# A change to a kernel

A Trainium2 kernel in Tile. Each change is traced through the code before it is run; then its result is given, and at the end why.

## The inputs

From the reference program:

~~~python
D_MODEL = 1024
BATCH = 1
SEQ = 512
DEPTH = 1
MEM_LEN = 256
EPS = 1e-6
GDN_HEADS = 4
GDN_DK = 128
GDN_DV = 128
GDN_CONV = 4
GDN_CHUNK = 64
QK_A = GDN_HEADS * GDN_DK
V_A = GDN_HEADS * GDN_DV
QKV_A = 2 * QK_A + V_A
CONV_CH = 512
CONV_K = 31
XA_HEADS = 4
XA_DH = 128
XA_W = XA_HEADS * XA_DH
N_BRANCH = 3
FFN_DIM = 2816
FFN_CONV = 3
IN_DIM = QKV_A + GDN_HEADS + GDN_HEADS + V_A + 2 * CONV_CH + XA_W + N_BRANCH * D_MODEL
kernel_name = "hybrid_gdn_conformer_xattn_block"
_drawn_inputs = setup_inputs
def setup_inputs(seed: int = 0) -> dict:
    key = jax.random.key(seed)
    ks = jax.random.split(key, 32)
    f32 = jnp.float32
    L = DEPTH
    def nrm(k, shape, fan_in):
        return jax.random.normal(k, shape, f32) * (fan_in ** -0.5)
    def gain(k, shape):
        return 1.0 + 0.02 * jax.random.normal(k, shape, f32)
    def bias(k, shape):
        return 0.02 * jax.random.normal(k, shape, f32)
    dt = jnp.exp(jax.random.uniform(ks[5], (L, GDN_HEADS), f32, math.log(1e-3), math.log(1e-1)))
    return {
        'x': jax.random.normal(ks[0], (BATCH, SEQ, D_MODEL), f32),
        'mem': jax.random.normal(ks[1], (BATCH, MEM_LEN, D_MODEL), f32),
        'norm_mix': gain(ks[2], (L, D_MODEL)),
        'w_in': nrm(ks[3], (L, D_MODEL, IN_DIM), D_MODEL),
        'gdn_conv_w': nrm(ks[4], (L, GDN_CONV, QKV_A), GDN_CONV),
        'gdn_dt_bias': dt + jnp.log(-jnp.expm1(-dt)),
        'gdn_a_log': jnp.log(jax.random.uniform(ks[6], (L, GDN_HEADS), f32, 1.0, 16.0)),
        'gdn_norm': gain(ks[7], (L, GDN_DV)),
        'w_gdn_out': nrm(ks[8], (L, V_A, D_MODEL), V_A),
        'cc_glu_b': bias(ks[9], (L, 2 * CONV_CH)),
        'cc_dw_w': nrm(ks[10], (L, CONV_K, CONV_CH), CONV_K),
        'cc_dw_b': bias(ks[11], (L, CONV_CH)),
        'cc_ln_w': gain(ks[12], (L, CONV_CH)),
        'cc_ln_b': bias(ks[13], (L, CONV_CH)),
        'w_cc_out': nrm(ks[14], (L, CONV_CH, D_MODEL), CONV_CH),
        'mem_norm': gain(ks[15], (L, D_MODEL)),
        'w_mem_kv': nrm(ks[16], (L, D_MODEL, 2 * XA_W), D_MODEL),
        'w_xa_out': nrm(ks[17], (L, XA_W, D_MODEL), XA_W),
        'gate_b': bias(ks[18], (L, N_BRANCH * D_MODEL)),
        'w_o': nrm(ks[19], (L, D_MODEL, D_MODEL), D_MODEL),
        'norm_ffn': gain(ks[20], (L, D_MODEL)),
        'w_up': nrm(ks[21], (L, D_MODEL, 2 * FFN_DIM), D_MODEL),
        'ffn_dw_w': nrm(ks[22], (L, FFN_CONV, FFN_DIM), FFN_CONV),
        'ffn_dw_b': bias(ks[23], (L, FFN_DIM)),
        'w_down': nrm(ks[24], (L, FFN_DIM, D_MODEL), FFN_DIM),
        'norm_final': gain(ks[25], (D_MODEL,)),
    }
def setup_inputs(seed=0):
    import zlib
    import numpy as np
    out = dict(_drawn_inputs(seed))
    spreads = {}
    factors = {'norm_mix': 4.114,
     'gdn_norm': 8.0,
     'cc_glu_b': 32.901,
     'cc_dw_b': 23.786,
     'cc_ln_w': 58.944,
     'cc_ln_b': 64.0,
     'mem_norm': 8.0,
     'gate_b': 8.0,
     'norm_ffn': 13.792,
     'ffn_dw_b': 19.186,
     'norm_final': 7.821}
    for name, (base, spread) in spreads.items():
        noise = np.random.default_rng([zlib.crc32(name.encode()), seed]).standard_normal(out[name].shape)
        drawn = base * np.exp(spread * noise) if base else spread * noise
        out[name] = __import__('jax').numpy.asarray(drawn.astype(out[name].dtype))
    for name, factor in factors.items():
        out[name] = (out[name] * factor).astype(out[name].dtype)
    return out
~~~

## The kernel

This version passes the check below.

~~~python
from collections import deque
from contextlib import ExitStack
import numpy as np
import concourse.bass as bass
import concourse.tile as tile
from concourse import mybir
from concourse._compat import with_exitstack
F32 = mybir.dt.float32
F32R = mybir.dt.float32r
AF = mybir.ActivationFunctionType
ALU = mybir.AluOpType
AX = mybir.AxisListType
P = 128
S = 512
LAG = 2
POOLC = (5, 6)
POOLX = (2, 5)
XQ = 3
XV = 4
KA = 1
PM = 6
PX = 11
PX2 = 2
WARM = 10
NSLOT = 72
D = 1024
KD = D // P
M = 256
H = 4
NT = S // P
F = 2816
NJ = F // P
EPS = 1e-6
SCALE = 128.0 ** -0.5
NEG = -1e30
_VEC = [("nmix", KD), ("nmem", KD), ("gconv", 12 * 4), ("gnorm", 1), ("glub", 8), ("dww", 4 * 31), ("dwb", 4),
        ("lnw", 4), ("lnb", 4), ("gateb", 24), ("nffn", KD), ("fdw", NJ * 3), ("fdb", NJ), ("nfin", KD),
        ("dt", H), ("alog", H), ("wab", KD * 8)]
VOFF, _o = {}, 0
for _n, _w in _VEC:
    VOFF[_n] = (_o, _w)
    _o += _w
NVEC = _o
_CM = [("ident", P), ("cum", P), ("suf", P), ("one", P), ("mid", P), ("neg", P), ("blk", P), ("par", 64), ("sel8", 8), ("sel4", 4), ("fold", 8)]
COFF, _o = {}, 0
for _n, _w in _CM:
    COFF[_n] = (_o, _w)
    _o += _w
NCM = _o
@with_exitstack
def hybrid_kernel(ctx: ExitStack, tc: tile.TileContext, xT, memT, wall, vecs, cms, yT):
    nc = tc.nc
    PS = bass.MemoryType.PSUM
    const = ctx.enter_context(tc.tile_pool(name="const", bufs=1))
    tp = ctx.enter_context(tc.tile_pool(name="tp", bufs=1))
    wraw = ctx.enter_context(tc.tile_pool(name="wraw", bufs=4))
    wsp = ctx.enter_context(tc.tile_pool(name="wsp", bufs=4))
    cp = ctx.enter_context(tc.tile_pool(name="cp", bufs=1))
    dp = ctx.enter_context(tc.tile_pool(name="dp", bufs=1, space=bass.MemoryType.DRAM))
    psm = ctx.enter_context(tc.tile_pool(name="psm", bufs=3, space=PS))
    psg = ctx.enter_context(tc.tile_pool(name="psg", bufs=4, space=PS))
    pss = ctx.enter_context(tc.tile_pool(name="pss", bufs=1, space=PS))
    ctx.enter_context(tc.manual_schedule(engines={mybir.EngineType.PE, mybir.EngineType.SP}))
    uid = [0]
    def nm(p):
        uid[0] += 1
        return f"{p}{uid[0]}"
    slots = deque(range(NSLOT))
    owner = {}
    low = [99]
    def T(shape=(P, S), dt=F32, n="t"):
        i = slots.popleft()
        low[0] = min(low[0], len(slots))
        t = tp.tile(list(shape), dt, name=nm(n), tag=f"slot{i}")
        owner[t.tensor.name] = i
        return t
    def free(*ts):
        for t in ts:
            slots.append(owner.pop(t.tensor.name))
    def C(shape, dt=F32, n="c"):
        return cp.tile(list(shape), dt, name=nm(n))
    def MM():
        return psm.tile([P, S], F32, name=nm("mm"), tag="mm")
    def G(shape=(P, S)):
        return psg.tile(list(shape), F32, name=nm("g"), tag="g")
    def SM(shape):
        return pss.tile(list(shape), F32, name=nm("sm"), tag="sm")
    V, A, G_, PE = nc.vector, nc.scalar, nc.gpsimd, nc.tensor
    def f(t):
        return t.bitcast(F32)
    def sl(t):
        return slice(t * P, (t + 1) * P)
    phases = {}
    def act(ph, out, in_, func, **kw):
        i = A.activation(out, in_, func, **kw)
        for j in phases.get(ph - 1, ()):
            tc.add_manual_dep(i.ins, j.ins.name,
                              mybir.DependencyInfo(mybir.DependencyClass.NoSync, mybir.DependencyReason.DATA),
                              reason="table phase")
        phases.setdefault(ph, []).append(i)
    def MNE(o, i, w):
        V.tensor_scalar(o, i, w, None, op0=ALU.mult)
    def split(src, hi, lo, scale=None, eng=V):
        if scale is None:
            A.copy(hi, src)
            eng.tensor_tensor(lo, src, f(hi), op=ALU.subtract)
        else:
            A.activation(hi, src, AF.Copy, scale=scale)
            V.scalar_tensor_tensor(lo, src, scale, f(hi), op0=ALU.mult, op1=ALU.subtract)
    def run(main, *bgs):
        cnt = [0.0] * len(bgs)
        for _ in main:
            for i, (g, period) in enumerate(bgs):
                cnt[i] += 1
                while cnt[i] >= period:
                    cnt[i] -= period
                    next(g, None)
    def drain(g):
        n = 0
        for _ in g:
            n += 1
        if n: print("drained", n)
    def chain(*gs):
        for g in gs:
            yield from g
    def rr(*gs):
        gs = list(gs)
        while gs:
            for g in list(gs):
                try:
                    next(g)
                    yield
                except StopIteration:
                    gs.remove(g)
    def pause(n):
        for _ in range(n):
            yield
    vec = const.tile([P, NVEC], F32, name="vec")
    cm = const.tile([P, NCM], F32, name="cm")
    mraw = [T((P, 2, M), n="mraw") for _ in range(4)]
    nc.sync.dma_start(vec[:, :2 * KD], vecs[:, :2 * KD])
    def vc(n, i=0, w=1):
        o = VOFF[n][0]
        return vec[:, o + i:o + i + w]
    def cmat(n):
        o, w = COFF[n]
        return cm[:, o:o + w]
    ident = cmat("ident")
    ones = const.tile([P, 1], F32, name="ones")
    V.memset(ones, 1.0)
    mhalf = const.tile([P, 16], F32, name="mhalf")
    G_.memset(mhalf, -0.5)
    warm = T(n="warm")
    V.memset(warm, 1.0)
    act(0, warm[:, :1], ones, AF.Exp)
    ps = G()
    for _ in range(WARM):
        PE.matmul(ps[:, :P], warm[:, P:2 * P], warm[:, :P], start=True, stop=True)
    free(warm)
    chunks = {}
    state = [0]
    AHEAD = 4
    pos = [4 * KD]
    def fetch(upto):
        while state[0] < min(upto, wall.shape[0]):
            c = state[0]
            raw = wraw.tile([P, 8 * P], F32, name=nm("raw"), tag="raw")
            n = 4 * P if c < 2 else 8 * P
            for o in range(0, 8 * P, n):
                nc.sync.dma_start(raw[:, o:o + n], wall[c][:, o:o + n])
            hi = wsp.tile([P, 8 * P], F32R, name=nm("whi"), tag="whi")
            lo = wsp.tile([P, 8 * P], F32R, name=nm("wlo"), tag="wlo")
            for o in range(0, 8 * P, n):
                c_ = slice(o, o + n)
                split(raw[:, c_], hi[:, c_], lo[:, c_], eng=G_ if c in POOLC else V)
            chunks[c] = (hi, lo)
            state[0] += 1
    def wtile(i, n=1):
        fetch(i // 8 + AHEAD)
        hi, lo = chunks[i // 8]
        o = (i % 8) * P
        return hi[:, o:o + n * P], lo[:, o:o + n * P]
    last = [None]
    def proj(ps, xh, xl, at=None):
        n = len(xh)
        for k in range(n):
            hi, lo = wtile(pos[0] if at is None else at + k)
            if at is None:
                pos[0] += 1
            PE.matmul(ps, hi, xh[k], start=(k == 0), stop=False)
            PE.matmul(ps, hi, xl[k], start=False, stop=False)
            last[0] = PE.matmul(ps, lo, xh[k], start=False, stop=(k == n - 1))
            yield
    def paced(ins):
        tc.add_manual_dep(ins.ins, last[0].ins.name,
                          mybir.DependencyInfo(mybir.DependencyClass.NoSync, mybir.DependencyReason.DATA),
                          reason="pace")
    def colsum(ps, sqs, ts):
        for t in ts:
            for i, s in enumerate(sqs):
                PE.matmul(ps[:, t:t + 1], s[:, sl(t)], ones, start=(i == 0), stop=(i == len(sqs) - 1))
    def invroot(dst, src, scale):
        n = dst.shape[1]
        t = C((P, n))
        V.tensor_scalar(t, src, float(scale), EPS, op0=ALU.mult, op1=ALU.add)
        G_.tensor_tensor(dst, t, mhalf[:, :n], op=ALU.pow)
    def bcast(ps, r, nt):
        for t in range(nt):
            PE.matmul(ps[:, sl(t)], r[:, t:t + 1].to_broadcast([P, P]), ident, start=True, stop=True)
    def rows(src, nt, nq, rt):
        hl = C((P, nt, 2 * nq), F32R)
        V.tensor_copy(hl[:, :, :nq], src)
        V.tensor_tensor(hl[:, :, nq:], src, f(hl[:, :, :nq]), op=ALU.subtract)
        yield from pause(1)
        ps = SM((P, S))
        for t in range(nt):
            PE.transpose(ps[:2 * nq, sl(t)], f(hl[:, t]), ident)
        A.copy(rt, ps[:2 * nq, :nt * P])
        yield
    def squares(tiles, add):
        acc = None
        for t in tiles:
            s = T(n="sq")
            A.activation(s, t, AF.Square)
            if acc is not None:
                add.tensor_tensor(s, s, acc, op=ALU.add)
                free(acc)
            acc = s
        return acc
    x = [T(n="x") for _ in range(KD)]
    mn = [T((P, 2, M), n="mn") for _ in range(4)]
    mh = [T((P, 2, M), F32R, n="mh") for _ in range(4)]
    ml = [T((P, 2, M), F32R, n="ml") for _ in range(4)]
    def load_mem(i):
        nc.sync.dma_start(mraw[i], memT[:, 2 * i:2 * i + 2])
        for k in range(2):
            MNE(mn[i][:, k], mraw[i][:, k], vc("nmem", 2 * i + k))
        split(mn[i], mh[i], ml[i])
    load_mem(0)
    fetch(1)
    load_mem(1)
    fetch(2)
    load_mem(2)
    load_mem(3)
    fetch(XV)
    xh = [T(dt=F32R, n="xh") for _ in range(KD)]
    xl = [T(dt=F32R, n="xl") for _ in range(KD)]
    for k in range(KD):
        nc.sync.dma_start(x[k], xT[:, k])
        split(x[k], xh[k], xl[k], vc("nmix", k))
        if k == XQ:
            fetch(5)
    nc.sync.dma_start(cm[:, :P], cms[:, :P])
    fetch(6)
    nc.sync.dma_start(vec[:, 2 * KD:], vecs[:, 2 * KD:])
    nc.sync.dma_start(cm[:, P:], cms[:, P:])
    msq = squares([m.rearrange("p a b -> p (a b)") for m in mraw], G_)
    G_.tensor_tensor(msq[:, :M], msq[:, :M], msq[:, M:], op=ALU.add)
    free(*mraw)
    rm, rx = C((P, 2)), C((P, NT))
    rmb = T((P, M), n="rmb")
    hh, hl = [], []
    def memnorm():
        yield from pause(PM)
        ps = SM((P, 2))
        colsum(ps, [msq], range(2))
        free(msq)
        invroot(rm, ps, 1.0 / D)
        yield from pause(5)
        ps = G((P, M))
        bcast(ps, rm, 2)
        V.tensor_copy(rmb, ps)
        yield
    rxb = T(n="rxb")
    def xnorm():
        xsq = squares(x, V)
        yield from pause(PX)
        ps = SM((P, NT))
        colsum(ps, [xsq], range(NT))
        free(xsq)
        invroot(rx, ps, 1.0 / D)
        yield from pause(PX2)
        ps = G()
        bcast(ps, rx, NT)
        V.tensor_copy(rxb, ps)
        yield
        for k in range(KD):
            t = T(n="h")
            V.scalar_tensor_tensor(t, x[k], vc("nmix", k), rxb, op0=ALU.mult, op1=ALU.mult)
            a, b = T(dt=F32R, n="hh"), T(dt=F32R, n="hl")
            split(t, a, b, eng=G_ if k in POOLX else V)
            free(t, x[k])
            hh.append(a)
            hl.append(b)
            yield
    km = [(T((P, 2, M), F32R, n="kmh"), T((P, 2, M), F32R, n="kml")) for _ in range(2)]
    vm = [(T(dt=F32R, n="vmh"), T(dt=F32R, n="vml")) for _ in range(2)]
    def mem_v():
        vps = [MM(), MM()]
        pos[0] = 4 * KD
        for k in range(KD):
            wh, wl = wtile(4 * k, 4)
            for m in range(2):
                a, b = mh[k // 2][:, k % 2, sl(m)], ml[k // 2][:, k % 2, sl(m)]
                PE.matmul(vps[m], a, wh, start=(k == 0), stop=False)
                PE.matmul(vps[m], a, wl, start=False, stop=False)
                PE.matmul(vps[m], b, wh, start=False, stop=(k == KD - 1))
                yield
        for m in range(2):
            t = T(n="vm")
            A.activation(t, vps[m], AF.Copy, scale=rm[:, m:m + 1])
            split(t, *vm[m], eng=G_)
            free(t)
    def mem_k():
        for h in range(H):
            if h == KA:
                proj_ab()
            ps = MM()
            yield from proj(ps[:, :M], [mh[k // 2][:, k % 2] for k in range(KD)],
                            [ml[k // 2][:, k % 2] for k in range(KD)])
            t = T((P, M), n="km")
            V.tensor_tensor(t, ps[:, :M], rmb, op=ALU.mult)
            split(t, *(a[:, h % 2] for a in km[h // 2]), eng=G_)
            free(t)
        free(rmb, *mn, *mh, *ml)
    wab = [T((P, 4, P), F32R, n="wab") for _ in range(2)]
    for i in range(2):
        wv = vc("wab", 32 * i, 32).rearrange("p (k c) -> p k c", c=8)
        G_.memset(f(wab[i]), 0.0)
        A.copy(wab[i][:, :, :8], wv)
        V.tensor_tensor(wab[i][:, :, 8:16], wv, f(wab[i][:, :, :8]), op=ALU.subtract)
    def C16():
        return C((P, NT, H))
    beta = C16()
    edec = C((P, 3, NT, H))
    eg, ekd, egl = edec[:, 0], edec[:, 1], edec[:, 2]
    dec = [T((P, H, P), n="dec") for _ in range(NT)]
    grow = T((16, S), F32R, n="grow")
    sel8 = const.tile([16, 8], F32R, name="sel8")
    V.tensor_copy(sel8, cmat("sel8")[:16])
    sel4 = const.tile([8, 4], F32R, name="sel4")
    V.tensor_copy(sel4, cmat("sel4")[:8])
    ps_ab = []
    def rep(ap):
        return ap.unsqueeze(1).to_broadcast([P, NT, H])
    def proj_ab():
        ps_ab.append(MM())
        for k in range(KD):
            w = wab[k // 4][:, k % 4]
            PE.matmul(ps_ab[0], w, hh[k], start=(k == 0), stop=False)
            PE.matmul(ps_ab[0], w, hl[k], start=False, stop=(k == KD - 1))
        free(*wab)
    def decay():
        yield from pause(8 * KA)
        abT = T((16, S), n="abT")
        V.tensor_copy(abT, ps_ab[0][:16])
        yield from pause(2)
        ps = SM((P, NT, 8))
        for t in range(NT):
            PE.matmul(ps[:, t], abT[:, sl(t)], cmat("fold")[:16], start=True, stop=True)
        free(abT)
        sa, sb, sc, sd = C16(), C16(), C16(), C16()
        ab = C((P, NT, 8))
        V.tensor_copy(ab, ps)
        ealog = C((P, H))
        act(0, ealog, vc("alog", 0, H), AF.Exp)
        V.tensor_tensor(sa, ab[:, :, :H], rep(vc("dt", 0, H)), op=ALU.add)
        V.scalar_tensor_tensor(sb, sa, -1.0, sa, op0=ALU.mult, op1=ALU.max)
        act(0, sb, sb, AF.Exp, scale=-1.0)
        V.tensor_scalar(sc, sb, 1.0, None, op0=ALU.add)
        V.scalar_tensor_tensor(sb, sc, -1.0, sb, op0=ALU.add, op1=ALU.subtract)
        V.reciprocal(sd, sc)
        V.tensor_tensor(sb, sb, sd, op=ALU.mult)
        act(0, sc, sc, AF.Ln)
        V.tensor_tensor(sc, sc, sb, op=ALU.subtract)
        V.scalar_tensor_tensor(sa, sa, 0.0, sc, op0=ALU.max, op1=ALU.add)
        V.scalar_tensor_tensor(sa, sa, -1.0, rep(ealog), op0=ALU.mult, op1=ALU.mult)
        act(0, beta, ab[:, :, H:], AF.Exp, scale=-1.0)
        V.tensor_scalar(beta, beta, 1.0, None, op0=ALU.add)
        V.reciprocal(beta, beta)
        yield from pause(8)
        ps = SM((P, 4, NT, H))
        for i, n in enumerate(("cum", "suf", "one", "mid")):
            PE.matmul(ps[:, i], cmat(n), sa, start=True, stop=True)
        act(0, edec, ps[:, :3], AF.Exp)
        mg = C((P, NT, 8))
        V.tensor_copy(mg[:, :, :H], ps[:, 3])
        V.tensor_copy(mg[:, :, H:], eg)
        yield from pause(3)
        yield from rows(mg, NT, 8, grow)
        yield from pause(2)
        for h in range(H):
            ps = G()
            PE.matmul(ps, sel8[:, h:h + 1].to_broadcast([16, P]), grow, start=True, stop=True)
            for t in range(NT):
                V.scalar_tensor_tensor(dec[t][:, h], ps[:, sl(t)], mg[:, t, h:h + 1], cmat("neg"),
                                       op0=ALU.subtract, op1=ALU.add)
            yield
        for t in range(NT):
            act(0, dec[t], dec[t], AF.Exp)
    och, ocl = [None] * H, [None] * H
    pps = []
    def scores(hp):
        for t in range(NT):
            ps = G((P, 2, M))
            for i in range(2):
                qh, ql = qc[2 * hp + i]
                kh, kl = km[hp]
                PE.matmul(ps[:, i], qh[:, sl(t)], kh[:, i], start=True, stop=False)
                PE.matmul(ps[:, i], qh[:, sl(t)], kl[:, i], start=False, stop=False)
                PE.matmul(ps[:, i], ql[:, sl(t)], kh[:, i], start=False, stop=True)
            nmx = C((P, 2))
            V.tensor_reduce(nmx, ps, axis=AX.X, op=ALU.max)
            V.tensor_scalar(nmx, nmx, -SCALE, None, op0=ALU.mult)
            e, z = T((P, 2, M), n="e"), C((P, 2))
            for i in range(2):
                act(0, e[:, i], ps[:, i], AF.Exp, scale=SCALE, bias=nmx[:, i:i + 1], accum_out=z[:, i:i + 1])
            V.reciprocal(z, z)
            for i in range(2):
                V.tensor_scalar(e[:, i], e[:, i], z[:, i:i + 1], None, op0=ALU.mult)
            pps.append(e)
            yield
        free(*km[hp], *qc[2 * hp], *qc[2 * hp + 1])
    def mixmem(hp):
        for i in range(2):
            h = 2 * hp + i
            pT = [(T(dt=F32R, n="pTh"), T(dt=F32R, n="pTl")) for _ in range(2)]
            for m in range(2):
                ps = G()
                for t in range(NT):
                    PE.transpose(ps[:, sl(t)], pps[hp * NT + t][:, i, sl(m)], ident)
                split(ps, *pT[m])
                yield
            yield
            ps = G()
            for m in range(2):
                (vh, vl), (ph, pl) = vm[m], pT[m]
                PE.matmul(ps, vh[:, sl(h)], ph, start=(m == 0), stop=False)
                PE.matmul(ps, vh[:, sl(h)], pl, start=False, stop=False)
                PE.matmul(ps, vl[:, sl(h)], ph, start=False, stop=(m == 1))
            och[h], ocl[h] = T(dt=F32R, n="och"), T(dt=F32R, n="ocl")
            split(ps, och[h], ocl[h])
            for a in pT:
                free(*a)
            yield
        free(*pps[hp * NT:(hp + 1) * NT])
        if hp:
            for a in vm:
                free(*a)
    qc = []
    def proj_qc():
        for h in range(H):
            ps = MM()
            yield from proj(ps, xh, xl)
            t = T(n="qc")
            V.tensor_tensor(t, ps, rxb, op=ALU.mult)
            qh, ql = T(dt=F32R, n="qch"), T(dt=F32R, n="qcl")
            split(t, qh, ql, eng=G_)
            free(t)
            qc.append((qh, ql))
        free(*xh, *xl)
    gm, gx = memnorm(), xnorm()
    next(gx)
    run(mem_v(), (gm, 1), (gx, 1))
    run(proj_qc(), (gx, 1))
    drain(gx)
    free(rxb)
    gd = decay()
    run(mem_k(), (gd, 1))
    u, cc = [], []
    def proj_glu(part):
        for c in range(4):
            ps = MM()
            yield from proj(ps, hh, hl)
            t = T(n="u")
            if part == 0:
                A.activation(t, ps, AF.Identity, bias=vc("glub", c))
                u.append(t)
            else:
                act(1, t, ps, AF.Sigmoid, bias=vc("glub", 4 + c))
                V.tensor_tensor(u[c], u[c], t, op=ALU.mult)
                free(t)
    def conv31():
        for c in range(4):
            a = T(n="cc")
            cc.append(a)
            V.tensor_scalar(a, u[c], vc("dww", c * 31 + 30), vc("dwb", c), op0=ALU.mult, op1=ALU.add)
            yield
            for s in range(1, 31):
                paced(V.scalar_tensor_tensor(a[:, s:], u[c][:, :S - s], vc("dww", c * 31 + 30 - s), a[:, s:],
                                             op0=ALU.mult, op1=ALU.add))
                yield
            free(u[c])
    ga = chain(gd, scores(0), scores(1), mixmem(0), mixmem(1))
    run(proj_glu(0), (ga, 1))
    drain(ga)
    run(proj_glu(1))
    def proj_conv(dst, c0):
        for c in range(c0, c0 + 4):
            ps = MM()
            yield from proj(ps, hh, hl)
            t = T(n="qkv")
            A.activation(t, ps, AF.Copy, scale=vc("gconv", c * 4 + 3))
            for s in range(1, 4):
                V.scalar_tensor_tensor(t[:, s:], ps[:, :S - s], vc("gconv", c * 4 + 3 - s), t[:, s:],
                                       op0=ALU.mult, op1=ALU.add)
            act(2, t, t, AF.Silu)
            dst.append(t)
    sz = []
    def proj_z():
        for h in range(H):
            ps = MM()
            yield from proj(ps, hh, hl)
            t = T(n="sz")
            act(2, t, ps, AF.Silu)
            sz.append(t)
    q, k_, v = [], [], []
    rq, rk = C16(), C16()
    kbc, kgc, kdc = C16(), C16(), C16()
    at = [T((P, H, P), n="at") for _ in range(NT)]
    qkm = []
    NB = P // 32
    d_in = dp.tile([NT * H * NB, 32 * P + 32], F32, name="d_in")
    d_out = dp.tile([NT * H * NB, 32, 2, 32], F32, name="d_out")
    tc32 = C((P, NT * H, 2, 32))
    def cb(c16, t):
        return c16[:, t].unsqueeze(2).to_broadcast([P, H, P])
    def l2(r, src):
        ps = SM((P, NT, H))
        for h in range(H):
            s = T(n="sq")
            A.activation(s, src[h], AF.Square)
            for t in range(NT):
                PE.matmul(ps[:, t, h:h + 1], s[:, sl(t)], ones, start=True, stop=True)
            free(s)
            yield
        invroot(r.rearrange("p t h -> p (t h)"), ps.rearrange("p t h -> p (t h)"), 1.0)
    def gdn_k():
        yield from l2(rk, k_)
        V.tensor_tensor(kbc, beta, rk, op=ALU.mult)
        V.tensor_tensor(kgc, kbc, eg, op=ALU.mult)
        V.tensor_tensor(kdc, ekd, rk, op=ALU.mult)
        yield from pause(6)
        krow = T((8, S), F32R, n="krow")
        yield from rows(kbc, NT, H, krow)
        yield from pause(2)
        kb = []
        for h in range(H):
            ps = G()
            PE.matmul(ps, sel4[:, h:h + 1].to_broadcast([8, P]), krow, start=True, stop=True)
            t = T(n="kb")
            V.tensor_tensor(t, k_[h], ps, op=ALU.mult)
            kb.append(t)
            yield
        free(krow)
        wr = d_in.rearrange("(t b) x -> t (b x)", t=NT * H)[:, :P * P].rearrange("t (p i) -> p t i", p=P)
        for t in range(NT):
            G_.tensor_tensor(dec[t], dec[t], cb(rk, t), op=ALU.mult)
            ps = G((P, H, P))
            for h in range(H):
                PE.matmul(ps[:, h], k_[h][:, sl(t)], kb[h][:, sl(t)], start=True, stop=True)
            V.tensor_tensor(at[t], ps, dec[t], op=ALU.mult)
            A.dma_start(wr[:, t * H:(t + 1) * H], at[t])
            yield
        free(*kb)
    def gdn_q():
        yield from l2(rq, q)
        for t in range(NT):
            ps = G((P, H, P))
            for h in range(H):
                PE.matmul(ps[:, h], k_[h][:, sl(t)], q[h][:, sl(t)], start=True, stop=True)
            o = T((P, H, P), n="qkm")
            V.tensor_tensor(o, ps, dec[t], op=ALU.mult)
            free(dec[t])
            qkm.append(o)
            yield
        for h in range(H):
            ps = G()
            PE.matmul(ps, sel8[:, H + h:H + h + 1].to_broadcast([16, P]), grow, start=True, stop=True)
            V.tensor_tensor(q[h], q[h], ps, op=ALU.mult)
            yield
        free(grow)
    def base_inverse():
        n = NT * H * NB
        blk = [T((n, 16, 32), n="blk") for _ in range(2)]
        ti = [T((n, 32, 16), n="ti") for _ in range(2)]
        rd = d_in[:, :32 * P].rearrange("q (j i) -> q j i", j=32)
        for a in range(2):
            A.dma_start(blk[a], rd[:, 16 * a:16 * a + 16, :32])
            G_.memset(ti[a], 0.0)
            G_.memset(ti[a].rearrange("p i c -> p (i c)")[:, 256 * a:256 * a + 256:17], 1.0)
        yield from pause(4)
        tmp = [T((n, S), n="tmp") for _ in range(2)]
        for j in range(31):
            for a, eng in enumerate((G_, V)):
                w, m = min(j + 1 - 16 * a, 16), 31 - j
                if w <= 0:
                    continue
                t = tmp[a][:, :m * w].rearrange("p (i c) -> p i c", c=w)
                eng.tensor_tensor(t, blk[j // 16][:, j % 16, j + 1:].unsqueeze(2).to_broadcast([n, m, w]),
                                  ti[a][:, j, :w].unsqueeze(1).to_broadcast([n, m, w]), op=ALU.mult)
                d = ti[a][:, j + 1:, :w]
                eng.tensor_tensor(d, d, t, op=ALU.subtract)
        free(*tmp, *blk)
        tit = [T((n, 16, 32), n="tit") for _ in range(2)]
        for a in (1, 0):
            V.tensor_copy(tit[a], ti[a].rearrange("p i c -> p c i"))
            A.dma_start(d_out[:, :, 0, 16 * a:16 * a + 16], ti[a])
            A.dma_start(d_out[:, 16 * a:16 * a + 16, 1], tit[a])
        free(*ti, *tit)
        A.dma_start(tc32.rearrange("p t a c -> p t (a c)"),
                    d_out.rearrange("(t b) i a c -> (b i) t (a c)", b=NB))
        yield
    tts, kds, kgs, vbs = [None] * NT, [None] * NT, [None] * NT, [None] * NT
    osq, oz = [], []
    st = [None]
    blkm = cmat("blk").rearrange("p (b c) -> p b c", c=32)
    parm = cmat("par").rearrange("p (b c) -> p b c", c=32)
    def invert(t):
        tc_ = tc32[:, t * H:(t + 1) * H]
        tm, tt_ = T((P, H, 64), n="tm"), T((P, H, P), n="tt")
        tts[t] = tt_
        G_.tensor_tensor(tm.rearrange("p h (b c) -> p h b c", c=32),
                         tc_[:, :, 0].unsqueeze(2).to_broadcast([P, H, 2, 32]),
                         parm.unsqueeze(1).to_broadcast([P, H, 2, 32]), op=ALU.mult)
        G_.tensor_tensor(tt_.rearrange("p h (b c) -> p h b c", c=32),
                         tc_[:, :, 1].unsqueeze(2).to_broadcast([P, H, NB, 32]),
                         blkm.unsqueeze(1).to_broadcast([P, H, NB, 32]), op=ALU.mult)
        lo = [slice(64 * p, 64 * p + 32) for p in range(2)]
        up = [slice(64 * p + 32, 64 * p + 64) for p in range(2)]
        ps = G((P, H, 32))
        for h in range(H):
            for a, b in zip(lo, up):
                PE.matmul(ps[b, h], at[t][a, h, b], tc_[a, h, 0], start=True, stop=True)
        m1 = T((P, H, 32), n="m1")
        for b in up:
            A.copy(m1[b], ps[b])
        yield
        px, py = G((P, H, 32)), G((P, H, 32))
        for h in range(H):
            for a, b in zip(lo, up):
                PE.matmul(px[b, h], tc_[b, h, 1], m1[b, h], start=True, stop=True)
                PE.matmul(py[a, h], m1[b, h], tc_[b, h, 1], start=True, stop=True)
        for a, b in zip(lo, up):
            V.tensor_scalar(tm[b, :, :32], px[b], -1.0, None, op0=ALU.mult)
            A.activation(tt_[a, :, b], py[a], AF.Copy, scale=-1.0)
        free(m1)
        yield
        a, b = slice(0, 64), slice(64, P)
        ps = G((P, H, 64))
        for h in range(H):
            PE.matmul(ps[b, h], at[t][a, h, b], tm[a, h], start=True, stop=True)
        m1 = T((P, H, 64), n="m1")
        A.copy(m1[b], ps[b])
        yield
        ps = G((P, H, 64))
        for h in range(H):
            PE.matmul(ps[a, h], m1[b, h], tt_[b, h, b], start=True, stop=True)
        V.tensor_scalar(tt_[a, :, b], ps[a], -1.0, None, op0=ALU.mult)
        free(tm, at[t], m1)
        yield
    def prep(t):
        ps = G((P, H, P))
        for h in range(H):
            PE.transpose(ps[:, h], k_[h][:, sl(t)], ident)
        if t < NT - 1:
            kds[t] = T((P, H, P), n="kd")
            V.tensor_tensor(kds[t], ps, cb(kdc, t), op=ALU.mult)
        if t:
            kgs[t] = T((P, H, P), n="kg")
            V.tensor_tensor(kgs[t], ps, cb(kgc, t), op=ALU.mult)
        yield
        ps = G((P, H, P))
        for h in range(H):
            PE.transpose(ps[:, h], v[h][:, sl(t)], ident)
        vbs[t] = T((P, H, P), n="vb")
        V.tensor_tensor(vbs[t], ps, cb(beta, t), op=ALU.mult)
        if t == NT - 1:
            free(*k_, *v)
        yield
    def scan(t):
        if t:
            ps = G((P, H, P))
            for h in range(H):
                PE.matmul(ps[:, h], kgs[t][:, h], tts[t][:, h], start=True, stop=True)
            nw = T((P, H, P), n="nw")
            A.activation(nw, ps, AF.Copy, scale=-1.0)
            free(kgs[t])
            yield
        ps = G((P, H, P))
        for h in range(H):
            PE.matmul(ps[:, h], tts[t][:, h], vbs[t][:, h], start=True, stop=(t == 0))
            if t:
                PE.matmul(ps[:, h], nw[:, h], st[0][:, h], start=False, stop=True)
        vn = T((P, H, P), n="vn")
        A.copy(vn, ps)
        free(tts[t], vbs[t])
        if t:
            free(nw)
        yield
        yield
        if t < NT - 1:
            ps = G((P, H, P))
            for h in range(H):
                PE.matmul(ps[:, h], kds[t][:, h], vn[:, h], start=True, stop=True)
            free(kds[t])
            sn = T((P, H, P), n="st")
            if t == 0:
                V.tensor_copy(sn, ps)
            else:
                for h in range(H):
                    V.scalar_tensor_tensor(sn[:, h], st[0][:, h], egl[:, t, h:h + 1], ps[:, h],
                                           op0=ALU.mult, op1=ALU.add)
            yield
        ps = G((P, H, P))
        for h in range(H):
            if t:
                PE.matmul(ps[:, h], st[0][:, h], q[h][:, sl(t)], start=True, stop=False)
            PE.matmul(ps[:, h], vn[:, h], qkm[t][:, h], start=(t == 0), stop=True)
        s = T((P, H, P), n="sq")
        A.activation(s, ps, AF.Square)
        osq.append(s)
        for h in range(H):
            if t == 0:
                oz.append(T(n="oz"))
            V.tensor_tensor(oz[h][:, sl(t)], ps[:, h], sz[h][:, sl(t)], op=ALU.mult)
        free(vn, qkm[t])
        if t:
            free(st[0])
        if t < NT - 1:
            st[0] = sn
        else:
            free(*q, *sz)
        yield
    oah, oal = [], []
    def out_norm():
        ps = SM((P, NT, H))
        for t in range(NT):
            for h in range(H):
                PE.matmul(ps[:, t, h:h + 1], osq[t][:, h], ones, start=True, stop=True)
            free(osq[t])
            if t % 2 == 0:
                yield
        rqs, ro = C16(), C16()
        V.tensor_scalar(rqs, rq, SCALE, None, op0=ALU.mult)
        V.tensor_tensor(ro, ps, rqs, op=ALU.mult)
        V.tensor_tensor(ro, ro, rqs, op=ALU.mult)
        rof = ro.rearrange("p t h -> p (t h)")
        invroot(rof, rof, 1.0 / P)
        V.tensor_tensor(ro, ro, rqs, op=ALU.mult)
        yield from pause(5)
        orow = T((8, S), F32R, n="orow")
        yield from rows(ro, NT, H, orow)
        yield from pause(2)
        for h in range(H):
            ps = G()
            PE.matmul(ps, sel4[:, h:h + 1].to_broadcast([8, P]), orow, start=True, stop=True)
            V.scalar_tensor_tensor(oz[h], oz[h], vc("gnorm"), ps, op0=ALU.mult, op1=ALU.mult)
            a, b = T(dt=F32R, n="oah"), T(dt=F32R, n="oal")
            split(oz[h], a, b)
            free(oz[h])
            oah.append(a)
            oal.append(b)
            yield
        free(orow)
    gc = conv31()
    run(proj_conv(k_, 4), (gc, 3))
    gk = gdn_k()
    run(proj_conv(q, 0), (gk, 1.3), (gc, 4))
    gq = chain(gk, base_inverse(), gdn_q())
    run(proj_conv(v, 8), (gq, 1), (gc, 4))
    gp = chain(gq, prep(0), prep(1))
    run(proj_z(), (chain(pause(8), gp), 2), (gc, 1.5))
    gi = chain(gp, pause(8), rr(invert(0), invert(1)), rr(invert(2), invert(3), chain(scan(0), prep(2), prep(3))),
               scan(1), pause(1), scan(2), pause(1), scan(3), pause(1), out_norm())
    mg_ = [None] * KD
    def branch(br, yh, yl, add):
        sgs = []
        for o in range(KD + LAG):
            if o < KD:
                ps = MM()
                yield from proj(ps, hh, hl)
                sg = T(n="sg")
                act(3, sg, ps, AF.Sigmoid, bias=vc("gateb", br * KD + o))
                sgs.append(sg)
            o -= LAG
            if o >= 0:
                if not yh:
                    raise RuntimeError("branch input")
                sg = sgs[o]
                ps = MM()
                yield from proj(ps, yh, yl)
                V.tensor_tensor(sg, sg, ps, op=ALU.mult)
                if mg_[o] is None:
                    mg_[o] = sg
                else:
                    add.tensor_tensor(mg_[o], mg_[o], sg, op=ALU.add)
                    free(sg)
        free(*yh, *yl)
    run(branch(2, och, ocl, G_), (gi, 1.6), (gc, 1.3))
    uh, ul = [], []
    def addup(ts):
        s = T(n="s")
        V.tensor_tensor(s, ts[0], ts[1], op=ALU.add)
        for t in ts[2:]:
            V.tensor_tensor(s, s, t, op=ALU.add)
        return s
    def lnorm():
        s = addup(cc)
        yield from pause(6)
        ps = SM((P, NT))
        colsum(ps, [s], range(NT))
        free(s)
        mu = C((P, NT))
        V.tensor_scalar(mu, ps, 1.0 / 512, None, op0=ALU.mult)
        yield from pause(2)
        ps = G()
        bcast(ps, mu, NT)
        for c in range(4):
            V.tensor_tensor(cc[c], cc[c], ps, op=ALU.subtract)
        s = squares(cc, V)
        yield from pause(10)
        ps = SM((P, NT))
        colsum(ps, [s], range(NT))
        free(s)
        rl = C((P, NT))
        invroot(rl, ps, 1.0 / 512)
        yield from pause(4)
        ps = G()
        bcast(ps, rl, NT)
        for c in range(4):
            V.tensor_tensor(cc[c], cc[c], ps, op=ALU.mult)
            sg = T(n="sg")
            act(3, sg, cc[c], AF.Sigmoid, scale=vc("lnw", c), bias=vc("lnb", c))
            A.activation(cc[c], cc[c], AF.Identity, scale=vc("lnw", c), bias=vc("lnb", c))
            V.tensor_tensor(cc[c], cc[c], sg, op=ALU.mult)
            a, b = T(dt=F32R, n="uh"), T(dt=F32R, n="ul")
            split(cc[c], a, b)
            free(cc[c], sg)
            uh.append(a)
            ul.append(b)
        yield
    gl = chain(gc, pause(30), lnorm())
    run(branch(0, oah, oal, G_), (gi, 1), (gl, 1))
    run(branch(1, uh, ul, V), (gl, 1))
    drain(gl)
    free(*hh, *hl)
    mgh, mgl = [], []
    for o in range(KD):
        a, b = T(dt=F32R, n="mgh"), T(dt=F32R, n="mgl")
        split(mg_[o], a, b)
        free(mg_[o])
        mgh.append(a)
        mgl.append(b)
    fh, fl, x1 = [], [], []
    fsq = [None]
    def proj_o():
        for o in range(KD):
            t = T(n="x1")
            nc.sync.dma_start(t, xT[:, o])
            ps = MM()
            yield from proj(ps, mgh, mgl)
            V.tensor_tensor(t, t, ps, op=ALU.add)
            x1.append(t)
            a, b = T(dt=F32R, n="fh"), T(dt=F32R, n="fl")
            split(t, a, b, vc("nffn", o))
            fh.append(a)
            fl.append(b)
            s = T(n="sq")
            A.activation(s, t, AF.Square)
            if o == 0:
                fsq[0] = s
            else:
                V.tensor_tensor(fsq[0], fsq[0], s, op=ALU.add)
                free(s)
    run(proj_o())
    free(*mgh, *mgl)
    rf = C((P, NT))
    rfb = T(n="rfb")
    def fnorm():
        yield from pause(5)
        ps = SM((P, NT))
        colsum(ps, fsq, range(NT))
        free(*fsq)
        invroot(rf, ps, 1.0 / D)
        yield from pause(5)
        ps = G()
        bcast(ps, rf, NT)
        V.tensor_copy(rfb, ps)
        yield
    ah, al = [], []
    def ffn_up():
        for j in range(NJ):
            ps = MM()
            yield from proj(ps, fh, fl)
            pv = G()
            gv = proj(pv, fh, fl)
            for _ in range(8 if j == 0 else 1):
                next(gv)
                yield
            g = T(n="fg")
            V.tensor_tensor(g, ps, rfb, op=ALU.mult)
            c = T(n="fc")
            A.activation(c, g, AF.Identity, scale=vc("fdw", 3 * j + 2), bias=vc("fdb", j))
            for s in (1, 2):
                V.scalar_tensor_tensor(c[:, s:], g[:, :S - s], vc("fdw", 3 * j + 2 - s), c[:, s:],
                                       op0=ALU.mult, op1=ALU.add)
            act(4, c, c, AF.Silu)
            free(g)
            G_.tensor_tensor(c, c, rfb, op=ALU.mult)
            yield from gv
            V.tensor_tensor(c, c, pv, op=ALU.mult)
            if j == NJ - 1:
                free(*fh, *fl)
            a, b = T(dt=F32R, n="ah"), T(dt=F32R, n="al")
            split(c, a, b)
            free(c)
            ah.append(a)
            al.append(b)
    gf = fnorm()
    run(ffn_up(), (gf, 1))
    nsq = [None, None]
    HS = S // 2
    def ffn_down():
        for o in range(KD - 1):
            ps = MM()
            yield from proj(ps, ah, al)
            V.tensor_tensor(x1[o], x1[o], ps, op=ALU.add)
            s = T(n="sq")
            A.activation(s, x1[o], AF.Square)
            if o == 0:
                nsq[0] = s
            else:
                V.tensor_tensor(nsq[0], nsq[0], s, op=ALU.add)
                free(s)
            A.activation(x1[o], x1[o], AF.Copy, scale=vc("nfin", o))
    rn = C((P, NT))
    def final_norm(t0, t1):
        c, n = slice(t0 * P, t1 * P), t1 - t0
        ps = SM((P, NT))
        colsum(ps, nsq, range(t0, t1))
        invroot(rn[:, t0:t1], ps[:, t0:t1], 1.0 / D)
        yield from pause(4)
        ps = G((P, n * P))
        bcast(ps, rn[:, t0:t1], n)
        w = 4 // n
        for o in range(0, KD, w):
            y = T((P, w, n * P), n="y")
            for k in range(w):
                if o + k == KD - 1:
                    V.scalar_tensor_tensor(y[:, k], x1[o + k][:, c], vc("nfin", o + k), ps, op0=ALU.mult, op1=ALU.mult)
                else:
                    V.tensor_tensor(y[:, k], x1[o + k][:, c], ps, op=ALU.mult)
            (nc.sync if o // w % 2 else A).dma_start(yT[o:o + w, :, c].rearrange("o p c -> p o c"), y)
        yield
    nsq[1] = T(n="sq")
    def last_tile(t0, t1):
        c, n = slice(t0 * P, t1 * P), (t1 - t0) * P
        ps = MM()
        yield from proj(ps[:, :n], [t[:, c] for t in ah], [t[:, c] for t in al], at=pos[0])
        V.tensor_tensor(x1[KD - 1][:, c], x1[KD - 1][:, c], ps[:, :n], op=ALU.add)
        A.activation(nsq[1][:, c], x1[KD - 1][:, c], AF.Square)
    run(ffn_down())
    run(last_tile(0, 2))
    run(last_tile(2, 4), (chain(pause(4), final_norm(0, 2)), 1))
    drain(final_norm(2, 4))
    print('low', low)
def _tiles(w):
    k, n = w.shape
    return w.reshape(k // P, P, n // P, P).transpose(2, 0, 1, 3).reshape(-1, P, P)
def _cols(v):
    return np.asarray(v).reshape(-1, P).T
def _layout(i):
    g = {n: np.asarray(a) for n, a in i.items()}
    w = g["w_in"][0]
    ab, z, glu, qc, gate = 1536, 1544, 2056, 3080, 3592
    kv = g["w_mem_kv"][0]
    parts = [kv[:, 512:].reshape(KD, P, 4, P).transpose(0, 2, 1, 3).reshape(-1, P, P)]
    parts += [_tiles(w[:, qc:qc + 512]), _tiles(kv[:, :512]), _tiles(w[:, glu:glu + 1024]), _tiles(w[:, 512:1024]),
              _tiles(w[:, :512]), _tiles(w[:, 1024:1536])]
    def mixed(br, wo):
        a = _tiles(w[:, gate + br * D:gate + (br + 1) * D]).reshape(KD, 8, P, P)
        b = _tiles(wo).reshape(KD, 4, P, P)
        seq = []
        for o in range(KD + LAG):
            seq += ([a[o]] if o < KD else []) + ([b[o - LAG]] if o >= LAG else [])
        return np.concatenate(seq)
    parts.append(_tiles(w[:, z:z + 512]))
    parts.append(mixed(2, g["w_xa_out"][0]))
    parts.append(mixed(0, g["w_gdn_out"][0]))
    parts.append(mixed(1, g["w_cc_out"][0]))
    parts.append(_tiles(g["w_o"][0]))
    up = g["w_up"][0]
    a = np.stack([_tiles(up[:, :F]).reshape(NJ, 8, P, P), _tiles(up[:, F:]).reshape(NJ, 8, P, P)], 1)
    parts.append(a.reshape(-1, P, P))
    parts.append(_tiles(g["w_down"][0]))
    wall = np.concatenate(parts)
    wall = wall.reshape(-1, 8, P, P).transpose(0, 2, 1, 3).reshape(-1, P, 8 * P)
    cw = g["gdn_conv_w"][0]
    dw = g["cc_dw_w"][0]
    fw = g["ffn_dw_w"][0]
    def taps(c):
        k, n = c.shape
        return c.reshape(k, n // P, P).transpose(2, 1, 0).reshape(P, -1)
    vec = {"nmix": _cols(g["norm_mix"][0]), "nmem": _cols(g["mem_norm"][0]), "gconv": taps(cw),
           "gnorm": _cols(g["gdn_norm"][0]), "glub": _cols(g["cc_glu_b"][0]), "dww": taps(dw),
           "dwb": _cols(g["cc_dw_b"][0]), "lnw": _cols(g["cc_ln_w"][0]), "lnb": _cols(g["cc_ln_b"][0]),
           "gateb": _cols(g["gate_b"][0]), "nffn": _cols(g["norm_ffn"][0]), "fdw": taps(fw),
           "fdb": _cols(g["ffn_dw_b"][0]), "nfin": _cols(g["norm_final"]),
           "dt": np.broadcast_to(g["gdn_dt_bias"][0], (P, H)), "alog": np.broadcast_to(g["gdn_a_log"][0], (P, H)),
           "wab": w[:, ab:ab + 8].reshape(KD, P, 8).transpose(1, 0, 2).reshape(P, -1)}
    vecs = np.concatenate([vec[n] for n, _ in _VEC], 1)
    r = np.arange(P)
    row, col = r[:, None], r[None, :]
    def sel(n):
        return (row % n == np.arange(n)[None, :]).astype(np.float32)
    c = {"ident": np.eye(P), "cum": row <= col, "suf": row > col, "one": np.ones((P, P)),
         "mid": ((row >= 64) & (row <= col)).astype(np.float32) - ((row < 64) & (row > col)),
         "neg": np.where(col >= row, 0.0, NEG), "blk": row // 32 == col // 32,
         "par": row // 32 % 2 == np.arange(64)[None, :] // 32, "sel8": sel(8), "sel4": sel(4), "fold": sel(8)}
    cms = np.concatenate([np.asarray(c[n], np.float32) for n, _ in _CM], 1)
    xT = g["x"][0].T.reshape(KD, P, S).transpose(1, 0, 2)
    memT = g["mem"][0].T.reshape(KD, P, M).transpose(1, 0, 2)
    return {"xT": xT, "memT": memT, "wall": wall, "vecs": vecs, "cms": cms}
_INS = ["xT", "memT", "wall", "vecs", "cms"]
def kernel(**inputs):
    import concourse.bacc as _bacc
    from concourse.bass_utils import run_bass_kernel_spmd as _run
    nc = _bacc.Bacc("TRN2", target_bir_lowering=False, num_devices=1)
    lay = _layout(inputs)
    arrays, args = {}, []
    for name in _INS:
        a = np.ascontiguousarray(lay[name])
        arrays[name] = a
        args.append(nc.dram_tensor(name, a.shape, mybir.dt.from_np(a.dtype), kind="ExternalInput").ap())
    args.append(nc.dram_tensor("yT", (KD, P, S), F32, kind="ExternalOutput").ap())
    with tile.TileContext(nc, schedule_with_timeline_sim=True) as tc:
        hybrid_kernel(tc, *args)
    r = _run(nc, [arrays], core_ids=[0])
    y = r.results[0]["yT"]
    return np.ascontiguousarray(y.reshape(D, S).T).reshape(1, S, D)
~~~

## The check

Each version is built for the chip and then run in the instruction-level simulator with its race detector on. The run must end, and the outputs must be finite and agree with the reference within bounds. A version can fail by a data race, a semaphore race, a deadlock, NaN or inf, wrong values, a read of memory that it has not written, or a refusal by the build. The simulator fills memory that was never written with NaN and refuses most reads of bytes that still belong to an earlier tile. Tile gives a tile its slot at its first write; tiles of one tag take their slots in the order in which the code first writes them, while other ready work may be reordered; a deadlock over slots is found when the kernel is built.

## Change 1, to the kernel above

~~~diff
--- before.py
+++ after.py
@@ -13,14 +13,16 @@
 P = 128
 S = 512
 LAG = 2
-POOLC = (5, 6)
+POOLC = (7, 9)
 POOLX = (2, 5)
-XQ = 3
+XQ = 2
+POOLS = (0, 2, 4)
 XV = 4
-KA = 1
-PM = 6
-PX = 11
-PX2 = 2
+KA = 2
+PM = 10
+PX = 27
+PX2 = 5
+PD = 15
 WARM = 10
 NSLOT = 72
 D = 1024
@@ -217,11 +219,14 @@
             PE.transpose(ps[:2 * nq, sl(t)], f(hl[:, t]), ident)
         A.copy(rt, ps[:2 * nq, :nt * P])
         yield
-    def squares(tiles, add):
+    def squares(tiles, add, pool=()):
         acc = None
-        for t in tiles:
+        for i, t in enumerate(tiles):
             s = T(n="sq")
-            A.activation(s, t, AF.Square)
+            if i in pool:
+                G_.tensor_tensor(s, t, t, op=ALU.mult)
+            else:
+                A.activation(s, t, AF.Square)
             if acc is not None:
                 add.tensor_tensor(s, s, acc, op=ALU.add)
                 free(acc)
@@ -243,6 +248,7 @@
     load_mem(2)
     load_mem(3)
     fetch(XV)
+    nc.sync.dma_start(cm[:, :P], cms[:, :P])
     xh = [T(dt=F32R, n="xh") for _ in range(KD)]
     xl = [T(dt=F32R, n="xl") for _ in range(KD)]
     for k in range(KD):
@@ -250,7 +256,6 @@
         split(x[k], xh[k], xl[k], vc("nmix", k))
         if k == XQ:
             fetch(5)
-    nc.sync.dma_start(cm[:, :P], cms[:, :P])
     fetch(6)
     nc.sync.dma_start(vec[:, 2 * KD:], vecs[:, 2 * KD:])
     nc.sync.dma_start(cm[:, P:], cms[:, P:])
@@ -273,7 +278,7 @@
         yield
     rxb = T(n="rxb")
     def xnorm():
-        xsq = squares(x, V)
+        xsq = squares(x, V, POOLS)
         yield from pause(PX)
         ps = SM((P, NT))
         colsum(ps, [xsq], range(NT))
@@ -378,7 +383,7 @@
         act(0, beta, ab[:, :, H:], AF.Exp, scale=-1.0)
         V.tensor_scalar(beta, beta, 1.0, None, op0=ALU.add)
         V.reciprocal(beta, beta)
-        yield from pause(8)
+        yield from pause(PD)
         ps = SM((P, 4, NT, H))
         for i, n in enumerate(("cum", "suf", "one", "mid")):
             PE.matmul(ps[:, i], cmat(n), sa, start=True, stop=True)
@@ -449,15 +454,18 @@
                 free(*a)
     qc = []
     def proj_qc():
-        for h in range(H):
-            ps = MM()
-            yield from proj(ps, xh, xl)
-            t = T(n="qc")
-            V.tensor_tensor(t, ps, rxb, op=ALU.mult)
-            qh, ql = T(dt=F32R, n="qch"), T(dt=F32R, n="qcl")
-            split(t, qh, ql, eng=G_)
-            free(t)
-            qc.append((qh, ql))
+        pss = []
+        for h in range(H + 1):
+            if h < H:
+                pss.append(MM())
+                yield from proj(pss[h], xh, xl)
+            if h:
+                t = T(n="qc")
+                V.tensor_tensor(t, pss[h - 1], rxb, op=ALU.mult)
+                qh, ql = T(dt=F32R, n="qch"), T(dt=F32R, n="qcl")
+                split(t, qh, ql, eng=G_)
+                free(t)
+                qc.append((qh, ql))
         free(*xh, *xl)
     gm, gx = memnorm(), xnorm()
     next(gx)
~~~

### Trace

1. The hunks in order.
- Constants: `POOLC` (7, 9) and `POOLX` unchanged pick the engine of a subtract; `XQ` 2 moves `fetch(5)`; `POOLS` is new; `KA` 2, `PM` 10, `PX` 27, `PX2` 5, `PD` 15 move trace positions in `memnorm`, `xnorm`, `mem_k`, `decay` (tags `mm`, `g`, `sm`).
- `squares`: tiles with index in `pool` are squared on `G_`.
- `cm[:, :P]` load moves ahead of the `x` loads on the SP queue.
- `xnorm` passes `POOLS`.
- `decay` pauses `PD` in place of 8.
- `proj_qc` evacuates head h-1 after the projection of head h; reads `rxb`, holds two `mm` tiles.

2. Driver arithmetic. `run` advances a period-1 background once per main yield. `mem_v` yields 8 × 2 = 16 times; `proj_qc` yields 4 × 8 = 32 times (the trip h = 4 has no yield); `mem_k` 32 times. Tile derives dependencies from trace order, so each reader must be traced after its writer.

3. `memnorm` with `PM` = 10. Is `rm` written before `scale=rm[:, m:m + 1]`, and `rmb` before `mem_k`? Nexts 1 to 10 are the pause. Next 11 runs `colsum`, `invroot(rm, ...)` and the first yield of `pause(5)`. Nexts 12 to 15 finish that pause. Next 16 runs `bcast` and `V.tensor_copy(rmb, ps)`. `gm` is never drained and gets exactly 16 nexts, the 16th after the last yield of `mem_v`. So `rmb` is traced on the last available next, and `rm` (next 11) precedes the tail of `mem_v`. Both are written in time, with no margin for `rmb`.

4. `xnorm` with `PX` = 27, `PX2` = 5. `next(gx)` is next 1 (squares, first pause yield). `mem_v` gives nexts 2 to 17. `proj_qc` yield n gives next 17 + n. The pause ends at next 27. Next 28 (yield 11) runs `colsum` and `invroot(rx, ...)` with the first `PX2` yield; nexts 29 to 32 finish it. Next 33 (yield 16) runs `bcast` and `V.tensor_copy(rxb, ps)`. The first read `V.tensor_tensor(t, pss[h - 1], rxb, ...)` stands in trip h = 1, after its projection, that is after yield 16 has returned from `run`. The write at yield 16 precedes the read. In the old loop the read came after yield 8, which the restructure avoids.

5. `hh`, `hl`: nexts 34 to 41 (yields 17 to 24) fill k = 0 to 7, before `free(rxb)` and before `proj_ab`. `x[k]` is freed after its reads. Nothing is missing.

6. `proj_qc` and tag `mm`, `bufs=3`. Order of tiles: `vps[0]`, `vps[1]`, `pss[0]`, `pss[1]`, `pss[2]`, `pss[3]`, then `mem_k`. The local name `pss` shadows the pool only inside `proj_qc`; `SM` closes over the outer one. `pss[1]` takes a `vps` slot, released by the `vm` copies, which need `rm` from PE work traced earlier. `pss[3]` needs a slot: `pss[0]` is released by the read needing `rxb`, whose `bcast` sits on PE at yield 16, ahead of `pss[2]`. No cycle under the manual PE order. Trip h = 4 evacuates `pss[3]`; `qc` gets 4 entries in order; `pos[0]` advances 32 tiles as before.

7. `KA` = 2 and `decay`. `pause(16)` takes nexts 1 to 16. `proj_ab()` is traced at the start of h = 2, after yield 16 and before yield 17. Next 17 reads `ps_ab[0][:16]`, which exists by then. Slot order: k0, k1, ab, k2, k3; ab and k2 are live together, k3 takes the third or a freed slot. The `abT` copy reads only earlier PE work.

8. `decay` with `PD` = 15. Next 17 starts `pause(2)`, next 18 ends it, next 19 runs the fold and softplus chain with the first `PD` yield; the pause ends at next 33. `mem_k` supplies only 32. The rest runs under `ga = chain(gd, scores(0), ...)`: next 33, then 34 (cumulative sums, `pause(3)` to 36), `rows` 37 and 38, pause 39 and 40, heads 41 to 44, then the final `Exp` of `dec`. That is 12 yields, plus 8 for `scores` and 16 for `mixmem`, 36 in all against 32 of `proj_glu(0)`; `drain(ga)` traces the remainder. All phase-0 activations precede phase 1 in `proj_glu(1)`, so the `table phase` edges point backwards. The `sm` tile of the fold is copied to `ab` at once, freeing the single slot.

9. Free slots. The deque hands out the oldest freed tag; a shortage raises at trace time. Start: 72, less `mraw` 4, `x` 8, `mn`/`mh`/`ml` 12, `xh`/`xl` 16 = 32. Then `msq` 1, `mraw` freed +4, `rmb`, `rxb`, `km`/`vm` 8, `wab` 2, `dec` 4, `grow` 1: 32 − 1 + 4 − 2 − 8 − 7 = 18. `at` comes later. `xsq` takes 1, `msq` returns 1. `hh`/`hl` cost a net 8, `qc` 8: 2 left near the end of `proj_qc`, plus `xsq` returned = 3 with all `qc` placed. The last trip holds 6 `qc` slots, so 5 free, and takes `t`, `qh`, `ql`. This end state equals the old one, and it fits. Later, `scores` starts after `mem_k` has freed 13 tiles, and `xh`, `xl` 16; `u` adds at most 4. No shortage.

10. GpSimd squares. `G_.tensor_tensor(s, t, t, op=ALU.mult)` has SBUF fp32 operands `[128, 512]`, legal: the Trainium skill, "GPSIMD Engine Reference", bars PSUM and warns about reads of partitions another core wrote; here every core keeps its own partitions, and the input comes from a DMA that Tile waits on. For i = 0 `s` becomes `acc`; i = 1 adds it on V across engines. The product is the same square. The `squares` call is traced inside `next(gx)`, after the `x` loads.

11. `POOLC` (7, 9). The GpSimd subtract into an F32R `lo` is the operand form chunks 5 and 6 used, SBUF only, all partitions aligned. Queue hazard: chunk 7's `lo` needs chunk 3's `wlo` slot (`bufs=4`), freed by `mem_v` matmuls at k = 6, 7. `fetch(6)` covers chunks 0 to 5; `wtile(24)` calls `fetch(7)` (chunk 6); chunk 7 is fetched at `wtile(32)`, after `mem_v`. GpSimd's `invroot(rm)` is traced earlier and is needed by none of those matmuls. Chunk 9 waits on chunk 5's matmuls (head 1, yields 9 to 16), and is fetched at `wtile(48)`, after them. The `rx` pow at yield 11 precedes it. No cycle.

12. `XQ` = 2. `fetch(5)` traces chunk 4 after `x[2]`. Its `raw` slot frees after chunk 0's split. Its `A.copy(hi, ...)` needs chunk 0's `whi` slot, freed by `mem_v` k = 0, 1, which need only `mh`, `ml`. ACT and DVE are not in the manual schedule, and those inputs are traced earlier. The slot frees independently of the x splits. The earlier `cm[:, :P]` load only precedes `ident`'s first use by more.

13. Weighing. No certain fault was found. The tight places are `rmb` at next 16 of 16 and `rxb` at yield 16, both traced one step before need. The riskiest new access is the read of `rxb` in `proj_qc`, closed by `if h:` placing it after the second projection, when `V.tensor_copy(rxb, ps)` has been traced. A residual risk is a slot deadlock in the build. The forecast is a pass.

Verdict before the run: it passes the check (chance of passing: 88 in 100).

### Result

The version passed the check.

## Why change 1 passed

A near version read memory that it had not written, or went out of bounds:

~~~text
RuntimeError: Attempt to read data for sbuf tensor rxb68_248 (id: 76) accessed memory that's uninitialized
~~~

From that version to this one:

~~~diff
--- before.py
+++ after.py
@@ -14,12 +14,14 @@
 S = 512
 LAG = 2
-POOLC = (5, 6)
+POOLC = (7, 9)
 POOLX = (2, 5)
-XQ = 3
+XQ = 2
+POOLS = (0, 2, 4)
 XV = 4
-KA = 1
+KA = 2
 PM = 10
-PX = 24
-PX2 = 3
+PX = 27
+PX2 = 5
+PD = 15
 WARM = 10
 NSLOT = 72
@@ -218,9 +220,12 @@
         A.copy(rt, ps[:2 * nq, :nt * P])
         yield
-    def squares(tiles, add):
+    def squares(tiles, add, pool=()):
         acc = None
-        for t in tiles:
+        for i, t in enumerate(tiles):
             s = T(n="sq")
-            A.activation(s, t, AF.Square)
+            if i in pool:
+                G_.tensor_tensor(s, t, t, op=ALU.mult)
+            else:
+                A.activation(s, t, AF.Square)
             if acc is not None:
                 add.tensor_tensor(s, s, acc, op=ALU.add)
@@ -244,4 +249,5 @@
     load_mem(3)
     fetch(XV)
+    nc.sync.dma_start(cm[:, :P], cms[:, :P])
     xh = [T(dt=F32R, n="xh") for _ in range(KD)]
     xl = [T(dt=F32R, n="xl") for _ in range(KD)]
@@ -251,5 +257,4 @@
         if k == XQ:
             fetch(5)
-    nc.sync.dma_start(cm[:, :P], cms[:, :P])
     fetch(6)
     nc.sync.dma_start(vec[:, 2 * KD:], vecs[:, 2 * KD:])
@@ -274,5 +279,5 @@
     rxb = T(n="rxb")
     def xnorm():
-        xsq = squares(x, V)
+        xsq = squares(x, V, POOLS)
         yield from pause(PX)
         ps = SM((P, NT))
@@ -379,5 +384,5 @@
         V.tensor_scalar(beta, beta, 1.0, None, op0=ALU.add)
         V.reciprocal(beta, beta)
-        yield from pause(8)
+        yield from pause(PD)
         ps = SM((P, 4, NT, H))
         for i, n in enumerate(("cum", "suf", "one", "mid")):
@@ -450,13 +455,16 @@
     qc = []
     def proj_qc():
-        for h in range(H):
-            ps = MM()
-            yield from proj(ps, xh, xl)
-            t = T(n="qc")
-            V.tensor_tensor(t, ps, rxb, op=ALU.mult)
-            qh, ql = T(dt=F32R, n="qch"), T(dt=F32R, n="qcl")
-            split(t, qh, ql, eng=G_)
-            free(t)
-            qc.append((qh, ql))
+        pss = []
+        for h in range(H + 1):
+            if h < H:
+                pss.append(MM())
+                yield from proj(pss[h], xh, xl)
+            if h:
+                t = T(n="qc")
+                V.tensor_tensor(t, pss[h - 1], rxb, op=ALU.mult)
+                qh, ql = T(dt=F32R, n="qch"), T(dt=F32R, n="qcl")
+                split(t, qh, ql, eng=G_)
+                free(t)
+                qc.append((qh, ql))
         free(*xh, *xl)
     gm, gx = memnorm(), xnorm()
~~~

The weakest place is the read of `rxb` in `proj_qc`. The rule comes from the code and the message: `run` interleaves the generators at trace time, so `V.tensor_copy(rxb, ps)` must be traced before `V.tensor_tensor(t, pss[h - 1], rxb, op=ALU.mult)`, or the read has no earlier writer to wait for.

`gx` gets 1 + 16 = 17 nexts before `proj_qc`, and the copy falls on next `PX` + `PX2` + 1. Here that is 33, after yield 16. The line `if h:` puts the first read after two projections of 8 yields, so the copy is traced immediately before it, with no spare yield.

The near version had `PX = 24` and `PX2 = 3`: the copy falls on next 28, after yield 11. Its loop read `rxb` in `V.tensor_tensor(t, ps, rxb, op=ALU.mult)` after yield 8, three yields early. The message names the tensor, `rxb68_248`, as uninitialized; it names no instruction, and this line is the first reader. On a chip head 0 of `qc` would likely be scaled by stale bytes (not run).

The original kernel had the same loop, protected by 11 + 2 + 1 = 14, a next inside `mem_v`. The pass settles the simulator run only.

The trace in hindsight. The forecast was right, by the right cause: step 4 placed the `rxb` copy at next 33, before the first read. Step 8, "8 for `scores` and 16 for `mixmem`, 36 in all": `mixmem` yields 4 per head over 4 heads, so 16 and 36 stand. Step 9 holds: `rmb`, `rxb`, `km`/`vm` 8, `wab` 2, `dec` 4, `grow` 1 give 35 − 17 = 18; `xsq` taken and `msq` returned leave 18, and 18 − 8 − 8 = 2 plus `xsq` returned is 3. Step 3 gave `rmb` "no margin", which holds: 10 + 5 + 1 = 16, the last next that `gm` gets. Step 13's "both traced one step before need" is false for `rmb`: its first read is in `mem_k`, after all of `proj_qc`, and it is tight only because `gm` is never drained. The pass settles the slot deadlock doubt.

To carry over. Where generators are interleaved by counted pauses and a pause constant changes, count the yields by hand and confirm that each background write is traced before the first main-loop read of that tile.
